# A change to a kernel

A Trainium2 kernel in raw Bass. Each change is traced through the code before it is run; then its result is given, and at the end why.

## The inputs

From the reference program:

~~~python
D_MODEL = 1024
BATCH = 1
SEQ = 256
DEPTH = 1
CHUNK = 64
EPS = 1e-6
N_BRANCH = 2
CONV_DIM = D_MODEL
CONV_WIDTH = 3
SSM_EXPAND = 2
D_SSM = SSM_EXPAND * D_MODEL
SSM_HEAD_DIM = 64
SSM_HEADS = D_SSM // SSM_HEAD_DIM
SSM_GROUPS = 8
SSM_STATE = 128
SSM_CONV_WIDTH = 4
SSM_CONV_DIM = D_SSM + 2 * SSM_GROUPS * SSM_STATE
DT_MIN = 1e-3
DT_MAX = 1e-1
D_FF = 4 * D_MODEL
N_MOD = 6
HEAD_DIM = 64
FOX_HEADS = 8
DIFF_HEADS = 4
FOX_WIDTH = FOX_HEADS * HEAD_DIM
DIFF_WIDTH = DIFF_HEADS * 2 * HEAD_DIM
MIX_WIDTH = FOX_WIDTH + DIFF_WIDTH
IN_WIDTH = 3 * FOX_WIDTH + FOX_HEADS + 3 * DIFF_WIDTH
D_FF_2 = ((8 * D_MODEL // 3 + 255) // 256) * 256
BLOCK_Q = 128
_drawn_inputs = setup_inputs
def setup_inputs(seed=0):
    out = dict(first_inputs(seed))
    for name, value in second_inputs(seed + 1).items():
        if name != "x":
            out[name + "_2"] = value
    return out
def setup_inputs(seed=0):
    import zlib
    import numpy as np
    out = dict(_drawn_inputs(seed))
    spreads = {}
    factors = {'ssm_conv_b': 8.0,
     'd_skip': 7.037,
     'ssm_norm_w': 3.275,
     'ln1_g_2': 8.0,
     'ln2_g_2': 8.0,
     'b_f_2': 8.0,
     'fox_qk_g_2': 8.0,
     'diff_qk_g_2': 8.0,
     'diff_lam_2': 3.197,
     'diff_norm_g_2': 26.428}
    for name, (base, spread) in spreads.items():
        noise = np.random.default_rng([zlib.crc32(name.encode()), seed]).standard_normal(out[name].shape)
        drawn = base * np.exp(spread * noise) if base else spread * noise
        out[name] = __import__('jax').numpy.asarray(drawn.astype(out[name].dtype))
    for name, factor in factors.items():
        out[name] = (out[name] * factor).astype(out[name].dtype)
    return out
~~~

## The kernel

This version passes the check below. Parts that the changes do not touch are left out, as marked.

~~~python
from contextlib import ExitStack
import numpy as np
import concourse.bass as bass
from concourse import mybir
F32 = mybir.dt.float32
F32R = mybir.dt.float32r
I32 = mybir.dt.int32
ALU = mybir.AluOpType
ACT = mybir.ActivationFunctionType
AX_X = mybir.AxisListType.X
P = 128
T = 256
TT = T // P
D = 1024
KB = D // P
CW = 256
NB = CW // P
DSSM = 2 * D
HEADS = 32
GROUPS = 8
HD = 64
DFF1 = 4 * D
DFF2 = 2816
EPS = 1e-6
NEG = -1.0e30
LAM_INIT = 0.2
NRAW, NHL, NACC, NF = 3, 3, 3, 4
U1, YC, YS, MG, U2, HID, U3, MX, U4, HID2 = 0, 8, 16, 32, 40, 48, 80, 88, 96, 104
class Step:
    def __init__(self, kind, j, src, kts, cols, act, kt0=0, k=0, nk=1):
        self.kind, self.j, self.src, self.kts, self.cols = kind, j, src, kts, cols
        self.act, self.kt0, self.k, self.nk = act, kt0, k, nk
        self.tokens_out = kind in ("dt", "fv", "dv", "fg")
        self.last = k == nk - 1
        self.g = None
def plan(a):
    steps = []
    def add(kind, j, w, r0, rows, c0, cols, act, kt0=0, k=0, nk=1):
        steps.append(Step(kind, j, w[r0:r0 + rows, c0:c0 + cols], rows // P, cols, act, kt0, k, nk))
    w_in = a["w_in"][0]
    GL, CB, CC, CX, Z, XBC = 0, 2 * D, 3 * D, 4 * D, 5 * D, 5 * D + DSSM
    DT = XBC + DSSM + 2 * GROUPS * P
# ... lines 43 to 66 left out
    for kind, j, c0 in (("dq", 0, 1544), ("dq", 1, 1800), ("dk", 0, 2056), ("dk", 1, 2312),
                        ("dv", 0, 2568), ("dv", 1, 2824), ("fg", 0, 1536), ("fq", 0, 0), ("fk", 0, 512),
                        ("fq", 1, 256), ("fk", 1, 768), ("fv", 0, 1024), ("fv", 1, 1280)):
# ... lines 70 to 87 left out
def build(nc, a, out):
    steps = plan(a)
    NS = len(steps)
    first = {}
    for n, s in enumerate(steps):
        first.setdefault((s.kind, s.j, s.k), n)
    start_of = {}
    for n, s in enumerate(steps):
        start_of.setdefault(s.kind, n)
    QK_ORDER = [(s.kind, s.j) for s in steps if s.kind in ("dq", "dk", "fq", "fk")]
    X0, C0, Z0, I0 = (start_of[k] for k in ("xbc", "cc", "z", "dq"))
    SCAN0 = C0 + 1
    NADA = 6 * D // CW
    ada_after = {}
    n_ada = 8
    for n in range(2, NS, 2):
        if n_ada < 2 * NADA:
            if n_ada == NADA and n < 38:
                continue
            ada_after[n] = n_ada
            n_ada += 1
    MOD1_AT, MOD2_AT = 36, max(ada_after) + 2
    stream = [("step", 0), ("step", 1)] + [("ada", n) for n in range(8)]
    for n in range(2, NS):
        stream.append(("step", n))
        if n - 2 in ada_after:
            stream.append(("ada", ada_after[n - 2]))
    for n in sorted(ada_after):
        if ("ada", ada_after[n]) not in stream:
            stream.append(("ada", ada_after[n]))
    raw_at = {item: r for r, item in enumerate(stream)}
    with ExitStack() as ctx, ExitStack() as programs:
        def sb(name, shape, dt=F32, stack=ctx):
            return stack.enter_context(nc.sbuf_tensor(name, shape, dt))
        sems = {}
        class Sems:
            def __call__(self, name):
                if name not in sems:
                    sems[name] = ctx.enter_context(nc.semaphore(name))
                return sems[name]
        S = Sems()
        raw = sb("raw", [P, NRAW, KB, CW])
# ... lines 130 to 135 left out
        cact = sb("cact", [P, 16])
        mod = sb("mod", [P, 96])
# ... lines 138 to 140 left out
        ones = sb("ones", [P, P])
# ... lines 142 to 146 left out
        eps = sb("eps", [P, 1])
        fr = sb("fr", [P, NF, T])
        stg = sb("stg", [P, 2, T + 3])
        cv = sb("cv", [P, 2, T])
        cct = sb("cct", [P, 2, T])
        gt = sb("gt", [P, 2, T])
        sq = sb("sq", [P, 4, T])
        rt = sb("rt", [P, 2, T])
        rb = sb("rb", [P, 2, T])
        seg = sb("seg", [P, 2, 3 * P])
        ex = sb("ex", [P, 2, 3 * P])
        sc = sb("sc", [P, 2, 3 * P])
        nmx = sb("nmx", [P, 2, 2])
        rs = sb("rs", [P, 2, 2])
        rr = sb("rr", [P, 2, 2])
        dtr = cct[:, :, :].rearrange("p a b -> p (a b)")[:, 0:6 * TT * HEADS]\
            .rearrange("p (a b) -> p a b", b=TT * HEADS)
        dt_sb = sb("dt_sb", [P, TT, HEADS])
        dta = sb("dta", [P, TT, HEADS])
        nac = sb("nac", [P, TT, HEADS])
        hb = sb("hb", [P, 3, HEADS])
        nega = sb("nega", [P, HEADS])
        dsk = sb("dsk", [P, HEADS // 2])
        bf = sb("bf", [P, 8])
# ... lines 171 to 198 left out
        acc = [ctx.enter_context(nc.psum_tensor(f"acc{i}", [P, 512], F32)) for i in range(NACC)]
        M0, M1, M2, M3, M4 = (ctx.enter_context(nc.psum_tensor(f"m{i}", [P, 512], F32)) for i in range(5))
        c_cols, ln_cols, ada_b = par[:, 0, 0:16], par[:, 0, 16:32], par[:, 0, 32:128]
        conv_w, norm_w, final_w = par[:, 1, 0:24], par[:, 1, 24:40], par[:, 1, 40:48]
        ln2_cols, ssm_b, qk_gain, dn_gain = par[:, 1, 48:64], par[:, 1, 64:96], par[:, 1, 96:100], par[:, 1, 100:101]
        ssm_w = par[:, 2, :]
        SH = [mod[:, 0:8], mod[:, 24:32], None, mod[:, 48:56], mod[:, 72:80]]
        SCL = [mod[:, 8:16], mod[:, 32:40], None, mod[:, 56:64], mod[:, 80:88]]
        GATE = [mod[:, 16:24], mod[:, 40:48], mod[:, 64:72], mod[:, 88:96]]
        LN = [ln_cols[:, 0:8], ln_cols[:, 8:16], None, ln2_cols[:, 0:8], ln2_cols[:, 8:16]]
        NORM_U = [U1, U2, None, U3, U4]
        NEG_LAM = small[:, 0:1]
        def dest(i):
            for base, hi, lo, n0 in ((HID2, hidh, hidl, 0), (U4, uh, ul, 0), (MX, mxh, mxl, None), (U3, uh, ul, 0),
                                     (HID, hidh, hidl, 0), (U2, uh, ul, 0), (MG, ych, ycl, 0), (YS, ysh, ysl, 0),
                                     (YC, ych, ycl, 0), (U1, uh, ul, 0)):
                if i >= base:
                    b = i - base
                    if n0 is None:
                        b = (b + 4) % 8
                    return hi[:, b, :], lo[:, b, :]
        def operands(base):
            return {U1: (uh, ul), YC: (ych, ycl), YS: (ysh, ysl), MG: (ych, ycl), U2: (uh, ul), HID: (hidh, hidl),
                    U3: (uh, ul), MX: (mxh, mxl), U4: (uh, ul), HID2: (hidh, hidl)}[base]
        def raw_of(item, s=None):
            slot = raw_at[item] % NRAW
            return raw[:, slot, 0:s.kts, 0:s.cols] if s else raw[:, slot, :, :]
        def wait_raw(eng, item):
            r = raw_at[item]
            eng.wait_ge(S(f"raw_in{r % NRAW}"), 16 * (r // NRAW + 1))
        rows = seg[:, :, :].rearrange("p a (b c) -> p (a b) c", c=P)
        N_PAR, N_VEC = 18, 5
        N_CONST = 20
        def drained(s, nb):
            i = NB * s.j + nb
            if s.kind in ("dq", "dk", "fq", "fk"):
                return "qk_raw", NB * QK_ORDER.index((s.kind, s.j)) + nb + 1
            return {
                "dt": ("dt_z", nb + 1), "fg": ("fg_z", nb + 1), "xbc": ("cv_init", i + 1), "cc": ("cc_out", i + 1),
                "cx": ("cx_in", i + 1), "cb": ("f_ready", YC + i + 1), "gc": ("gate", i + 1), "gs": ("gate", 9 + i),
                "co": ("gate_used", i + 1), "so": ("gate_used", 9 + i), "z": ("sz_done", i + 1),
                "wo": ("x_ready", KB + i + 1), "dn": ("x_ready", 2 * KB + i + 1), "o2": ("x_ready", 4 * KB + i + 1),
                "d2": ("x_ready", 5 * KB + i + 1), "up": ("relu", i + 1), "gt": ("silu_g", i + 1),
                "u2": ("f_ready", HID2 + i + 1), "dv": ("v_out", i + 1), "fv": ("v_out", 5 + i),
            }[s.kind]
        def product_of(w):
            if not 0 <= w < 16 or (w < 8 and w % 2 == 0):
                return None
            return w // 2 if w < 8 else w - 4
# ... lines 248 to 250 left out
        def wait_step(eng, n):
            if steps[n].last:
                eng.wait_ge(S("acc_ready"), steps[n].g + NB)
            else:
                eng.wait_ge(S("part_done"), unfinished[n + 1])
        def row_loads():
            st = rows
            def vec(name, n):
                ap = a[name]
                return ap[0].rearrange("(b f) -> b f", f=P) if len(ap.shape) == 2 else ap.rearrange("(b f) -> b f", f=P)
            return [
                (st[0:8, 0, :], vec("c", 8)), (st[8:16, 0, :], vec("c_2", 8)),
                (st[16:24, 0, :], vec("ln1", 8)), (st[24:32, 0, :], vec("ln2", 8)),
                (st[32:80, 0, :], vec("b_ada", 48)), (st[80:128, 0, :], vec("b_ada_2", 48)),
                (st[0:24, 1, :], a["conv_w"][0].rearrange("k (b f) -> (k b) f", f=P)),
                (st[24:40, 1, :], vec("ssm_norm_w", 16)), (st[40:48, 1, :], vec("final_norm", 8)),
                (st[48:56, 1, :], vec("ln1_g_2", 8)), (st[56:64, 1, :], vec("ln2_g_2", 8)),
                (st[64:96, 1, :], vec("ssm_conv_b", 32)),
                (st[96:98, 1, 0:HD], a["fox_qk_g_2"][0]), (st[96:98, 1, HD:P], a["fox_qk_g_2"][0]),
                (st[98:100, 1, 0:HD], a["diff_qk_g_2"][0]), (st[98:100, 1, HD:P], a["diff_qk_g_2"][0]),
                (st[100:101, 1, :], a["diff_norm_g_2"]),
                (st[:, 2, :], a["ssm_conv_w"][0].rearrange("k (b f) -> (k b) f", f=P)),
            ]
        def row_vectors():
            return [(hb[:, 0, :], a["dt_bias"].to_broadcast([P, HEADS])), (hb[:, 1, :], a["a_log"].to_broadcast([P, HEADS])),
                    (hb[:, 2, :], a["d_skip"].to_broadcast([P, HEADS])), (bf[:, :], a["b_f_2"].to_broadcast([P, 8])),
                    (lamw[:, :, :].rearrange("p a b -> p (a b)"),
                     a["diff_lam_2"].rearrange("o a b -> o (a b)").to_broadcast([P, 4 * HD]))]
        block = programs.enter_context(nc.Block())
        @block.sync
        def _(sp):
            x_tok = xdt[:, :, 0:D]
            sp.dma_start(x_tok, a["x"][0].rearrange("(a p) d -> p a d", p=P)).then_inc(S("x_in"), 16)
            sp.wait_ge(S("par_zero"), 1)
            for dst, src in row_loads():
                sp.dma_start(dst, src).then_inc(S("par_in"), 16)
            for r, item in enumerate(stream):
                if r == 1:
                    for dst, src in row_vectors():
                        sp.dma_start(dst, src).then_inc(S("vec_in"), 16)
                if r >= NRAW:
                    kind, n = stream[r - NRAW]
                    if kind == "step":
                        sp.wait_ge(S("lo_ready"), n + 1)
                    else:
                        sp.wait_ge(S("ada_used"), n + 1)
                kind, n = item
                if kind == "step":
                    s = steps[n]
                    dst, src = raw_of(item, s), s.src
                else:
                    w, c = (a["w_ada"][0], n) if n < NADA else (a["w_ada_2"][0], n - NADA)
                    dst, src = raw_of(item), w[:, c * CW:(c + 1) * CW]
                sp.dma_start(dst, src.rearrange("(k p) n -> p k n", p=P)).then_inc(S(f"raw_in{r % NRAW}"), 16)
            for b in range(KB):
                sp.wait_ge(S("out_ready"), b + 1)
                sp.dma_start(out[0].rearrange("(a p) d -> p a d", p=P)[:, :, b * P:(b + 1) * P],
                             outb[:, :, b * P:(b + 1) * P]).then_inc(S("out_done"), 16)
            sp.wait_ge(S("out_done"), 16 * KB)
        @block.gpsimd
        def _(pool):
            pool.memset(rows[:, 0:3, :], 0.0).then_inc(S("par_zero"), 1)
            pool.memset(ident[:, :], 0.0).then_inc(S("pc"), 1)
            pool.memset(ones[:, :], 1.0).then_inc(S("pc"), 1)
            pool.memset(blk64[:, :], 0.0).then_inc(S("pc"), 1)
            pool.memset(tri[:, :], 1.0).then_inc(S("pc"), 1)
# ... lines 317 to 342 left out
            def lo_part(i):
                hi, lo = dest(i)
                pool.wait_ge(S("act_hi"), i + 1)
                pool.tensor_tensor(lo, fr[:, i % NF, :], hi.bitcast(F32), ALU.subtract).then_inc(S("act_lo"), 1)
# ... lines 347 to 381 left out
                if s.kind == "o2" and s.j == 0:
                    for i in range(MX, U4):
                        lo_part(i)
                if s.kind == "gt" and s.j == 0:
                    for i in range(U4, HID2):
                        lo_part(i)
                if s.kind == "u2":
                    for nb in range(NB):
                        lo_part(HID2 + NB * s.j + nb)
        @block.scalar
        def _(act):
            def split_hi(n):
                s = steps[n]
                wait_raw(act, ("step", n))
                if n >= NHL:
                    wait_step(act, n - NHL)
                act.activation(w_hi[:, n % NHL, 0:s.kts, 0:s.cols], raw_of(("step", n), s), ACT.Copy)\
                   .then_inc(S("hi_ready"), 1)
            def hi_part(i, shift=None):
                hi, _ = dest(i)
                x = fr[:, i % NF, :]
                act.wait_ge(S("f_ready"), i + 1)
                if shift is None:
                    act.activation(hi, x, ACT.Copy).then_inc(S("act_hi"), 1)
                else:
                    act.activation(hi, x, ACT.Identity, bias=shift)
                    act.activation(x, x, ACT.Identity, bias=shift).then_inc(S("act_hi"), 1)
            def x_square(i):
                act.wait_ge(S("x_ready"), i + 1)
                if i >= 4:
                    act.wait_ge(S("xsum_done"), i - 3)
                act.activation(sq[:, i % 4, :], xT[:, i % KB, :], ACT.Square).then_inc(S("xsq"), 1)
            def x_root(n):
                act.wait_ge(S("xsum_done"), KB * (n + 1))
                act.activation(rt[:, 0, :], M4[:, 0:T], ACT.Sqrt, bias=eps[:, :], scale=1.0 / D)\
                   .then_inc(S("xroot"), 1)
            def x_norm(n):
                x_root(n)
                if NORM_U[n] is not None:
                    for b in range(KB):
                        hi_part(NORM_U[n] + b, SH[n][:, b:b + 1])
            chain = [0]
            def link(ins):
                chain[0] += 1
                ins.then_inc(S("act_chain"), 1)
                act.wait_ge(S("act_chain"), chain[0])
            def log1p_exp_parts(w, z, k):
                act.wait_ge(S(("dt_z", "fg_z")[k]), NB)
                link(act.activation(w[:, 0, :], z, ACT.Abs))
                act.activation(w[:, 1, :], w[:, 0, :], ACT.Exp, scale=-1.0).then_inc(S("sp_e"), 1)
                act.wait_ge(S("sp_w"), k + 1)
                act.activation(w[:, 3, :], w[:, 2, :], ACT.Ln).then_inc(S("sp_ln"), 1)
            act.wait_ge(S("pc"), N_CONST)
            act.wait_ge(S("par_done"), 1)
            act.activation(cact[:, :], c_cols, ACT.Silu).then_inc(S("cact"), 1)
            for i in range(KB):
                x_square(i)
            split_hi(0)
            split_hi(1)
            act.wait_ge(S("vec_in"), 16 * N_VEC)
            act.activation(nega[:, :], hb[:, 1, :], ACT.Exp).then_inc(S("nega"), 1)
            act.wait_ge(S("lam_dots"), 1)
            act.activation(small[:, 4:6], small[:, 2:4], ACT.Exp).then_inc(S("lam_exp"), 1)
            x_norm(0)
            def attn_tick(m):
                if m < 16:
                    b = m % 2
                    act.wait_ge(S("mx_done"), m + 1)
                    if m >= 2:
                        if product_of(m - 2) is None:
                            act.wait_ge(S("p_done"), m)
                        else:
                            act.wait_ge(S("tr_done"), product_of(m - 2) + 1)
                    act.activation(ex[:, b, 0:P], seg[:, b, 0:P], ACT.Exp, bias=nmx[:, b, 0:1],
                                   accum_out=rs[:, b, 0:1])
                    act.activation(ex[:, b, P:3 * P], seg[:, b, P:3 * P], ACT.Exp, bias=nmx[:, b, 1:2],
                                   accum_out=rs[:, b, 1:2]).then_inc(S("ex_done"), 1)
                c = product_of(m - 2)
                if c is not None:
                    act.wait_ge(S("tr_done"), c + 1)
                    if c >= 2:
                        act.wait_ge(S("pv_done"), c - 1)
                    act.activation(sc[:, c % 2, :], M3[:, 0:3 * P], ACT.Copy).then_inc(S("pt_done"), 1)
                c = product_of(m - 4)
                if c is not None and c < 4:
                    act.wait_ge(S("o_copied"), c + 1)
                    act.activation(sq[:, 0, :], cv[:, c % 2, :], ACT.Square).then_inc(S("osq"), 1)
                c = product_of(m - 5)
                if c is not None and c < 4:
                    act.wait_ge(S("osum"), c + 1)
                    if c:
                        act.wait_ge(S("f_ready"), MX + c)
# ... lines 474 to 480 left out
            def out_copy(b):
                act.wait_ge(S("otr_done"), b + 1)
                act.activation(outb[:, :, b * P:(b + 1) * P], (M3, M4)[b % 2][:, 0:T].rearrange("p (a c) -> p a c", c=P),
                               ACT.Copy).then_inc(S("out_ready"), 1)
            jq = 0
            for n in range(NS):
# ... lines 487 to 494 left out
                for nb in range(NB):
# ... lines 496 to 546 left out
                    if s.kind in ("fv", "dv"):
                        o = (4 * (s.kind == "dv")) * P + s.j * CW
                        act.activation(v[:, nb, o:o + CW], ps, ACT.Copy).then_inc(free, 1)
                    prev = steps[n - 1].kind if n else ""
                    if nb == 0 and prev in ("dq", "dk", "fq", "fk"):
# ... lines 552 to 557 left out
                    if X0 <= n and NB * (n - X0) + nb - 1 in range(32):
# ... lines 559 to 561 left out
                        act.wait_ge(S("conv_done"), i + 1)
                        act.activation(dst, cv[:, i % 2, :], ACT.Silu).then_inc(S("silu_done"), 1)
                    if s.kind == "cb":
                        hi_part(YC + NB * s.j + nb)
# ... lines 566 to 570 left out
                        hi_part(HID2 + NB * s.j + nb)
                    for kind, norm in (("wo", 1), ("dn", 2), ("o2", 4)):
                        if s.kind == kind and s.last:
                            x_square(KB * norm + NB * s.j + nb)
                    q = NB * (n - SCAN0) + nb
                    if 0 <= q < HEADS:
                        if q % 4 == 0:
                            g = q // 4
                            act.wait_ge(S("scores"), g + 1)
                            if g >= 2:
                                act.wait_ge(S("mul_done"), 4 * (g - 1))
                            act.activation(sc[:, g % 2, :], M3[:, 0:3 * P], ACT.Copy).then_inc(S("sc_done"), 1)
                        act.wait_ge(S("seg_done"), q + 1)
                        if q >= 2:
                            act.wait_ge(S("y_done"), q - 1)
                        act.activation(ex[:, q % 2, :], seg[:, q % 2, :], ACT.Exp).then_inc(S("exp_done"), 1)
                    if n >= I0 + 7 and NB * (n - I0 - 7) + nb < 12:
                        attn_tick(NB * (n - I0 - 7) + nb)
                if s.kind == "dt":
# ... lines 590 to 617 left out
        def _(pe):
            free = {}
            def take(bank):
                if bank in free:
                    pe.wait_ge(S(free[bank][0]), free[bank][1])
# ... lines 623 to 628 left out
            for b in range(KB):
                name, bank = (("M1", M1), ("M2", M2), ("M3", M3))[b % 3]
                take(name)
                for t in range(TT):
                    ins = pe.transpose(bank[:, t * P:(t + 1) * P], xdt[:, t, b * P:(b + 1) * P], ident[:, :])
                ins.then_inc(S("xt_done"), 1)
                free[name] = ("x_ready", b + 1)
            def x_sum(i):
                b = i % KB
                if b == 0:
                    take("M4")
                pe.wait_ge(S("xsq"), i + 1)
                pe.matmul(M4[:, 0:T], ones[:, :], sq[:, i % 4, :], start=(b == 0), stop=(b == KB - 1))\
                  .then_inc(S("xsum_done"), 1)
                if b == KB - 1:
                    free["M4"] = ("xroot", i // KB + 1)
            for i in range(KB):
                x_sum(i)
            def ada(n):
                if n == 8:
                    pe.wait_ge(S("mod_done"), 1)
                if n == NADA:
                    pe.wait_ge(S("mod_done"), 2)
                wait_raw(pe, ("ada", n))
                w = raw_of(("ada", n))
                cc = 8 * (n >= NADA)
                for nb in range(NB):
                    col = NB * n + nb
                    for k in range(KB):
                        ins = pe.matmul(M0[:, col:col + 1], w[:, k, nb * P:(nb + 1) * P], cact[:, cc + k:cc + k + 1],
                                        start=(k == 0), stop=(k == KB - 1))
                ins.then_inc(S("ada_used"), 1)
            pe.wait_ge(S("cact"), 1)
            for n in range(8):
                ada(n)
            def product(n, nb):
                s = steps[n]
                g = s.g + nb
                H, L = operands(s.act)
                out_ = acc[g % NACC]
                if nb == 0:
                    pe.wait_ge(S("lo_ready"), n + 1)
                if s.k == 0 and g >= NACC:
                    name, value = drained(*block_of[g - NACC])
                    pe.wait_ge(S(name), value)
                for kt in range(s.kts):
                    need = U4 if s.act == MX else s.act + s.kt0 + kt + 1
                    if need > seen[0]:
                        pe.wait_ge(S("act_lo"), need)
                        seen[0] = need
                    x_hi, x_lo = H[:, s.kt0 + kt, :], L[:, s.kt0 + kt, :]
                    wh, wl = w_hi[:, n % NHL, kt, 0:s.cols], w_lo[:, n % NHL, kt, 0:s.cols]
                    if s.tokens_out:
                        o = out_[:, 0:s.cols]
                        x_hi, x_lo = x_hi[:, nb * P:(nb + 1) * P], x_lo[:, nb * P:(nb + 1) * P]
                        pairs = ((x_hi, wh), (x_hi, wl), (x_lo, wh))
                    else:
                        o = out_[:, 0:T]
                        wh, wl = wh[:, nb * P:(nb + 1) * P], wl[:, nb * P:(nb + 1) * P]
                        pairs = ((wh, x_hi), (wh, x_lo), (wl, x_hi))
                    for i, (l, r) in enumerate(pairs):
                        ins = pe.matmul(o, l, r, start=(s.k == 0 and kt == 0 and i == 0),
                                        stop=(s.last and kt == s.kts - 1 and i == 2))
                if s.last:
                    ins.then_inc(S("acc_ready"), 1)
                elif nb == NB - 1:
                    ins.then_inc(S("part_done"), 1)
            seen = [0]
            block_of = [(s_, nb_) for s_ in steps if s_.k == 0 for nb_ in range(NB)]
            def scan_slot(q):
                if q % 4 == 0 and q < HEADS:
# ... lines 700 to 703 left out
                    B, C = bct[:, g, :], bct[:, GROUPS + g, :]
                    pe.matmul(M3[:, 0:T], B[:, 0:P], C, start=True, stop=True)
                    pe.matmul(M3[:, T:T + P], B[:, P:T], C[:, P:T], start=True, stop=True).then_inc(S("scores"), 1)
                    free["M3"] = ("sc_done", g + 1)
                if q < HEADS:
# ... lines 709 to 712 left out
                    pe.matmul(bank[:, P:T], dta[:, 1, q:q + 1].to_broadcast([P, P]), tri[:, 0:P], start=False,
                              stop=True).then_inc(S("bc_done"), 1)
                h = q - 2
                if 0 <= h < HEADS:
# ... lines 717 to 722 left out
                    pe.matmul(M4[o:o + HD, P:T], xdt[:, 1, h * HD:(h + 1) * HD], ex[:, h % 2, T:T + P], start=False,
                              stop=True).then_inc(S("y_done"), 1)
                    if h % 2:
                        free["M4"] = ("yadd_done", h // 2 + 1)
            def x_transpose(i):
                bank = ("M3", "M4")[i % 2]
                pe.wait_ge(S("silu_done"), 16 + i + 1)
                take(bank)
                b = (M3, M4)[i % 2]
                for t in range(TT):
                    ins = pe.transpose(b[:, t * P:(t + 1) * P], xs[:, i, t * P:(t + 1) * P], ident[:, :])
                ins.then_inc(S("xs_t"), 1)
                free[bank] = ("xdt_done", i + 1)
            def attn_tick(m):
                if m < 16:
# ... lines 738 to 751 left out
                    pe.matmul(bank[:, 0:P], q[:, 0:P], k[:, 0:P], start=True, stop=True)
                    pe.matmul(bank[:, P:3 * P], q[:, P:T], k, start=True, stop=True).then_inc(S("s_done"), 1)
                    if m >= 8:
                        f = m - 8
# ... lines 756 to 759 left out
                        pe.matmul(M0[:, P:T], lf[:, 1, f:f + 1].to_broadcast([P, P]), tri[:, 0:P], start=False,
                                  stop=True).then_inc(S("fbc_done"), 1)
                        free["M0"] = ("nb_done", f + 1)
                c = product_of(m - 2)
# ... lines 764 to 789 left out
                if c is not None and c < 4:
                    pe.wait_ge(S("osq"), c + 1)
                    take("M0")
                    pe.matmul(M0[:, 0:T], ones[:, :], sq[:, 0, :], start=True, stop=True).then_inc(S("osum"), 1)
                    free["M0"] = ("oroot", c + 1)
            def out_transpose(b):
                bank = ("M3", "M4")[b % 2]
                take(bank)
                pe.wait_ge(S("x_ready"), 5 * KB + b + 1)
                t_ = (M3, M4)[b % 2]
                for t in range(TT):
                    ins = pe.transpose(t_[:, t * P:(t + 1) * P], xT[:, b, t * P:(t + 1) * P], ident[:, :])
                ins.then_inc(S("otr_done"), 1)
                free[bank] = ("out_ready", b + 1)
            free["M0"] = ("mod_done", 3)
            jq = 0
            for n in range(NS):
                s = steps[n]
                for nb in range(NB):
                    product(n, nb)
                    if n == X0 + 2 and nb == 0:
                        pe.wait_ge(S("dta_done"), 1)
                        take("M3")
                        for t in range(TT):
                            o = M3[:, t * HEADS:(t + 1) * HEADS]
                            if t:
                                pe.matmul(o, ones[:, :], dta[:, 0, :], start=True, stop=False)
                            ins = pe.matmul(o, tri[:, 0:P], dta[:, t, :], start=(t == 0), stop=True)
                        ins.then_inc(S("ac_done"), 1)
                        free["M3"] = ("nac_done", 1)
                    slot = NB * (n - X0) + nb
# ... lines 821 to 829 left out
                    if nb == 0 and n and steps[n - 1].kind in ("dq", "dk", "fq", "fk"):
# ... lines 831 to 834 left out
                        jq += 1
                        ins.then_inc(S("qsum_done"), 1)
                        free["M0"] = ("qroot", jq)
                    if n >= I0 + 7 and NB * (n - I0 - 7) + nb < 12:
# ... lines 839 to 841 left out
                    if s.kind == "fq" and s.j == 0 and nb == 1:
                        pe.wait_ge(S("lf_done"), 1)
                        take("M0")
                        for t in range(TT):
# ... lines 846 to 848 left out
                            ins = pe.matmul(o, tri[:, 0:P], lf[:, t, :], start=(t == 0), stop=True)
                        ins.then_inc(S("fc_done"), 1)
                        free["M0"] = ("fcum_done", 1)
                zs = n - Z0
                if 1 <= zs < 9:
                    take("M3")
                    pe.wait_ge(S("zsq"), NB * zs)
                    for i in range(NB):
                        ins = pe.matmul(M3[:, 0:T], ones[:, :], sq[:, 2 * (zs % 2) + i, :], start=(i == 0), stop=(i == 1))
                    ins.then_inc(S("zsum_done"), 1)
                    free["M3"] = ("zroot", zs)
                if n in ada_after:
                    ada(ada_after[n])
                if s.kind == "wo" and s.j == 3:
                    x_sum(2 * KB - 1)
                if s.kind == "dn" and s.j == 3 and s.last:
                    x_sum(3 * KB - 2)
                    x_sum(3 * KB - 1)
                    for b in range(KB):
                        x_sum(3 * KB + b)
                if s.kind == "fv" and s.j == 1:
                    for m in range(12, 21):
# ... lines 871 to 876 left out
        def _(dve):
            chain = [0]
            def link(ins):
                chain[0] += 1
                ins.then_inc(S("dve_chain"), 1)
                dve.wait_ge(S("dve_chain"), chain[0])
            def split_lo(n):
                s = steps[n]
                dve.wait_ge(S("hi_ready"), n + 1)
                hi, lo = (w[:, n % NHL, 0:s.kts, 0:s.cols] for w in (w_hi, w_lo))
                dve.tensor_tensor(lo, raw_of(("step", n), s), hi.bitcast(F32), ALU.subtract).then_inc(S("lo_ready"), 1)
            def f_slot(i):
                if i >= NF:
                    dve.wait_ge(S("act_lo"), i - NF + 1)
                return fr[:, i % NF, :]
            def take_mod(n, c0, c1):
                dve.wait_ge(S("ada_used"), c1 // NB)
                dve.tensor_tensor(mod[:, c0:c1], M0[:, c0:c1], ada_b[:, c0:c1], ALU.add).then_inc(S("mod_done"), 1)
            def make_gain(n):
                link(dve.scalar_tensor_tensor(gain[:, n, :], SCL[n], 1.0, LN[n], ALU.add, ALU.mult))
            def x_norm(n):
                dve.wait_ge(S("xroot"), n + 1)
                link(dve.reciprocal(rb[:, 0, :], rt[:, 0, :]))
                for b in range(KB):
                    if NORM_U[n] is None:
                        dve.scalar_tensor_tensor(xT[:, b, :], xT[:, b, :], final_w[:, b:b + 1], rb[:, 0, :], ALU.mult,
                                                 ALU.mult).then_inc(S("x_ready"), 1)
                    else:
                        i = NORM_U[n] + b
                        dve.scalar_tensor_tensor(f_slot(i), xT[:, b, :], gain[:, n, b:b + 1], rb[:, 0, :], ALU.mult,
                                                 ALU.mult).then_inc(S("f_ready"), 1)
            def softplus(w, z, k, sign):
                dve.wait_ge(S("sp_e"), k + 1)
                link(dve.tensor_scalar(w[:, 2, :], w[:, 1, :], 1.0, None, ALU.add))
                dve.tensor_scalar(w[:, 4, :], w[:, 2, :], -1.0, None, ALU.add).then_inc(S("sp_w"), 1)
                dve.wait_ge(S("sp_w"), k + 1)
                link(dve.tensor_tensor(w[:, 4, :], w[:, 1, :], w[:, 4, :], ALU.subtract))
                link(dve.reciprocal(w[:, 0, :], w[:, 2, :]))
                link(dve.tensor_tensor(w[:, 4, :], w[:, 4, :], w[:, 0, :], ALU.mult))
                dve.wait_ge(S("sp_ln"), k + 1)
                link(dve.tensor_tensor(w[:, 4, :], w[:, 4, :], w[:, 3, :], ALU.add))
                link(dve.tensor_scalar(w[:, 0, :], z, sign, 0.0, ALU.mult, ALU.max))
                link(dve.tensor_tensor(w[:, 4, :], w[:, 4, :], w[:, 0, :], ALU.add))
            dve.wait_ge(S("pc"), N_CONST)
            dve.wait_ge(S("par_t"), 3)
            for i, bank in enumerate((M1, M2, M3)):
                ins = dve.tensor_copy(par[:, i, :], bank[:, 0:P])
            ins.then_inc(S("par_done"), 1)
            for b in range(KB):
                dve.wait_ge(S("xt_done"), b + 1)
                dve.tensor_copy(xT[:, b, :], (M1, M2, M3)[b % 3][:, 0:T]).then_inc(S("x_ready"), 1)
            dve.wait_ge(S("vec_in"), 16 * N_VEC)
            link(dve.tensor_tensor(lamw[:, 0, :], lamw[:, 0, :], lamw[:, 1, :], ALU.mult))
            link(dve.tensor_tensor(lamw[:, 2, :], lamw[:, 2, :], lamw[:, 3, :], ALU.mult))
            dve.tensor_reduce(small[:, 2:3], lamw[:, 0, :], AX_X, ALU.add)
            dve.tensor_reduce(small[:, 3:4], lamw[:, 2, :], AX_X, ALU.add).then_inc(S("lam_dots"), 1)
            split_lo(0)
            split_lo(1)
            dve.wait_ge(S("par_done"), 1)
            link(dve.tensor_scalar(small[:, 6:7], qk_gain[:, 0:1], HD ** -0.5, None, ALU.mult))
            link(dve.tensor_scalar(small[:, 7:8], qk_gain[:, 2:3], HD ** -0.5, None, ALU.mult))
            link(dve.tensor_scalar(small[:, 8:9], dn_gain, 1.0 - LAM_INIT, None, ALU.mult))
            dve.wait_ge(S("lam_exp"), 1)
            link(dve.tensor_tensor(small[:, 1:2], small[:, 5:6], small[:, 4:5], ALU.subtract))
            link(dve.tensor_scalar(small[:, 0:1], small[:, 1:2], -LAM_INIT, None, ALU.add))
            for half in range(2):
                link(dve.tensor_copy(dsk[half * HD:(half + 1) * HD, :], hb[half * HD:(half + 1) * HD, 2, half:HEADS:2]))
            dve.wait_ge(S("nega"), 1)
            link(dve.tensor_scalar(nega[:, :], nega[:, :], -1.0, None, ALU.mult))
            take_mod(0, 0, 16)
            dve.wait_ge(S("mod_done"), 1)
            make_gain(0)
            x_norm(0)
            def seg_slot(q):
                if q < HEADS:
                    bank = (M1, M2)[q % 2]
                    dve.wait_ge(S("bc_done"), q + 1)
                    if q >= 2:
                        dve.wait_ge(S("exp_done"), q - 1)
# ... lines 956 to 959 left out
                if q >= 3 and q % 2:
                    p = (q - 3) // 2
                    dve.wait_ge(S("y_done"), 2 * p + 2)
                    dve.scalar_tensor_tensor(xs[:, p, :], xs[:, p, :], dsk[:, p:p + 1], M4[:, 0:T], ALU.mult,
                                             ALU.add).then_inc(S("yadd_done"), 1)
            def attn_tick(m):
# ... lines 966 to 988 left out
                if m < 16:
                    b = m % 2
                    bank = (M1, M2)[b]
                    L = seg[:, b, :]
# ... lines 993 to 1007 left out
                    dve.tensor_reduce(nmx[:, b, 0:1], L[:, 0:P], AX_X, ALU.max, negate=True)
                    dve.tensor_reduce(nmx[:, b, 1:2], L[:, P:3 * P], AX_X, ALU.max, negate=True).then_inc(S("mx_done"), 1)
                c = product_of(m - 4)
                if c is not None and c < 4:
                    dve.wait_ge(S("pv_done"), c + 1)
                    dve.tensor_copy(cv[:, c % 2, :], M4[:, 0:T]).then_inc(S("o_copied"), 1)
                if c is not None and c >= 4 and c % 2:
                    dve.wait_ge(S("pv_done"), c + 1)
                    dve.tensor_copy(f_slot(MX + 4 + (c - 4) // 2), M4[:, 0:T]).then_inc(S("f_ready"), 1)
            def link_l(ins, m):
                ins.then_inc(S("l_done"), 1)
                dve.wait_ge(S("l_done"), m + 1)
            jq = 0
            for n in range(NS):
                s = steps[n]
                if n + 2 < NS:
                    split_lo(n + 2)
                if n == MOD1_AT:
                    take_mod(1, 16, 48)
                    dve.wait_ge(S("mod_done"), 2)
                    make_gain(1)
                if n == MOD2_AT:
                    take_mod(2, 48, 96)
                    dve.wait_ge(S("mod_done"), 3)
                    make_gain(3)
                    make_gain(4)
                for nb in range(NB):
                    bank = acc[(s.g + nb) % NACC]
                    ps, free = bank[:, 0:T], S(drained(s, nb)[0])
                    ready = lambda: dve.wait_ge(S("acc_ready"), s.g + nb + 1)
                    if s.kind == "dt":
                        ready()
                        dve.tensor_tensor(dtr[:, 0, nb * HEADS:(nb + 1) * HEADS], bank[:, 0:HEADS], hb[:, 0, :],
                                          ALU.add).then_inc(free, 1)
                    if s.kind == "fg":
                        ready()
                        dve.tensor_tensor(dtr[:, 0, nb * 8:(nb + 1) * 8], bank[:, 0:8], bf[:, :], ALU.add).then_inc(free, 1)
                    if s.kind == "xbc":
# ... lines 1046 to 1049 left out
                        for tap in (2, 1, 0):
# ... lines 1051 to 1053 left out
                            if tap:
                                link(ins)
                        ins.then_inc(S("conv_done"), 1)
                    slot = NB * (n - X0) + nb
                    if 18 <= slot < 34:
# ... lines 1059 to 1126 left out
                    if s.kind == "fq" and s.j == 0 and nb == 1:
                        dve.wait_ge(S("fc_done"), 1)
                        dve.tensor_copy(fcum[:, :, :].rearrange("p a b -> p (a b)"), M0[:, 0:16]).then_inc(S("fcum_done"), 1)
                    if n == X0 + 2 and nb == 0:
                        dve.wait_ge(S("ac_done"), 1)
# ... lines 1132 to 1142 left out
                                      ALU.mult).then_inc(S("lf_done"), 1)
                zs = n - Z0
                if 2 <= zs < 10:
                    dve.wait_ge(S("zroot"), zs - 1)
                    link(dve.reciprocal(rb[:, 0, :], rt[:, 0, :]))
                    for nb in range(NB):
                        b = NB * (zs - 2) + nb
                        dve.scalar_tensor_tensor(f_slot(YS + b), xs[:, b, :], norm_w[:, b:b + 1], rb[:, 0, :], ALU.mult,
                                                 ALU.mult).then_inc(S("f_ready"), 1)
                if s.kind == "wo" and s.j == 3:
                    x_norm(1)
                if s.kind == "dn" and s.j == 3 and s.last:
                    x_norm(2)
                    x_norm(3)
                if s.kind == "fv" and s.j == 1:
                    for m in range(12, 21):
                        attn_tick(m)
                if s.kind == "o2" and s.j == 3:
                    x_norm(4)
_INS = ["x", "c", "w_ada", "b_ada", "ln1", "ln2", "w_in", "conv_w", "ssm_conv_w", "ssm_conv_b", "dt_bias", "a_log",
# ... lines 1163 to 1165 left out
def kernel(**inputs):
# ... lines 1167 to 1172 left out
    for name in _INS:
        x = _np.ascontiguousarray(inputs[name])
        arrays[f"in_{name}"] = x
        args[name] = nc.dram_tensor(f"in_{name}", x.shape, _mybir.dt.from_np(x.dtype), kind="ExternalInput").ap()
    out = nc.dram_tensor("out", (1, T, D), F32, kind="ExternalOutput").ap()
# ... lines 1178 to 1181 left out
~~~

## The check

Each version is built for the chip and then run in the instruction-level simulator with its race detector on. The run must end, and the outputs must be finite and agree with the reference within bounds. A version can fail by a data race, a semaphore race, a deadlock, NaN or inf, wrong values, a read of memory that it has not written, or a refusal by the build. The simulator fills memory that was never written with NaN and refuses most reads of bytes that still belong to an earlier tile.

## Change 1, to the kernel above

~~~diff
--- before.py
+++ after.py
@@ -97,25 +97,19 @@
     QK_ORDER = [(s.kind, s.j) for s in steps if s.kind in ("dq", "dk", "fq", "fk")]
     X0, C0, Z0, I0 = (start_of[k] for k in ("xbc", "cc", "z", "dq"))
     SCAN0 = C0 + 1
-    NADA = 6 * D // CW
-    ada_after = {}
-    n_ada = 8
-    for n in range(2, NS, 2):
-        if n_ada < 2 * NADA:
-            if n_ada == NADA and n < 38:
-                continue
-            ada_after[n] = n_ada
-            n_ada += 1
-    MOD1_AT, MOD2_AT = 36, max(ada_after) + 2
-    stream = [("step", 0), ("step", 1)] + [("ada", n) for n in range(8)]
+    NA0 = 2 * D // CW
+    NCOL = 12 * KB - NB * NA0
+    XCOL = 2 * KB
+    col_step = [1 + m if m < XCOL else SCAN0 + 17 + m - XCOL for m in range(NCOL)]
+    col_at = {n: m for m, n in enumerate(col_step)}
+    MOD1_AT, MOD2_AT, MOD3_AT = (col_step[c - NB * NA0 - 1] + 4 for c in (48, 64, 96))
+    stream = [("step", 0), ("step", 1)] + [("ada", n) for n in range(NA0)]
     for n in range(2, NS):
         stream.append(("step", n))
-        if n - 2 in ada_after:
-            stream.append(("ada", ada_after[n - 2]))
-    for n in sorted(ada_after):
-        if ("ada", ada_after[n]) not in stream:
-            stream.append(("ada", ada_after[n]))
-    raw_at = {item: r for r, item in enumerate(stream)}
+        if n - 4 in col_at:
+            stream.append(("col", col_at[n - 4]))
+    raw_stream = [item for item in stream if item[0] != "col"]
+    raw_at = {item: r for r, item in enumerate(raw_stream)}
     with ExitStack() as ctx, ExitStack() as programs:
         def sb(name, shape, dt=F32, stack=ctx):
             return stack.enter_context(nc.sbuf_tensor(name, shape, dt))
@@ -153,9 +147,10 @@
         sq = sb("sq", [P, 4, T])
         rt = sb("rt", [P, 2, T])
         rb = sb("rb", [P, 2, T])
-        seg = sb("seg", [P, 2, 3 * P])
-        ex = sb("ex", [P, 2, 3 * P])
-        sc = sb("sc", [P, 2, 3 * P])
+        maps = sb("maps", [P, 3 * 2 * 3 * P])
+        seg, ex, sc = (maps[:, i * 6 * P:(i + 1) * 6 * P].rearrange("p (a b) -> p a b", b=3 * P) for i in range(3))
+        colw = maps[:, 0:2 * KB * P].rearrange("p (s k c) -> p s k c", s=2, c=P)
+        cols = maps[:, 2 * KB * P:(2 * KB + 2) * P].rearrange("p (s c) -> p s c", c=P)
         nmx = sb("nmx", [P, 2, 2])
         rs = sb("rs", [P, 2, 2])
         rr = sb("rr", [P, 2, 2])
@@ -208,6 +203,8 @@
         LN = [ln_cols[:, 0:8], ln_cols[:, 8:16], None, ln2_cols[:, 0:8], ln2_cols[:, 8:16]]
         NORM_U = [U1, U2, None, U3, U4]
         NEG_LAM = small[:, 0:1]
+        def mod_bank(col):
+            return M0 if col < NB * NA0 + XCOL else M1
         def dest(i):
             for base, hi, lo, n0 in ((HID2, hidh, hidl, 0), (U4, uh, ul, 0), (MX, mxh, mxl, None), (U3, uh, ul, 0),
                                      (HID, hidh, hidl, 0), (U2, uh, ul, 0), (MG, ych, ycl, 0), (YS, ysh, ysl, 0),
@@ -284,23 +281,34 @@
             sp.wait_ge(S("par_zero"), 1)
             for dst, src in row_loads():
                 sp.dma_start(dst, src).then_inc(S("par_in"), 16)
-            for r, item in enumerate(stream):
+            for item in stream:
+                kind, n = item
+                if kind == "col":
+                    if n == 0:
+                        sp.wait_ge(S("par_done"), 1)
+                    elif n == XCOL:
+                        sp.wait_ge(S("y_done"), HEADS)
+                    if n >= 2:
+                        sp.wait_ge(S("col_sum"), n - 1)
+                    w, c = (a["w_ada"][0], n + NB * NA0) if n + NB * NA0 < 48 else (a["w_ada_2"][0], n + NB * NA0 - 48)
+                    sp.dma_start(colw[:, n % 2, :, :], w[:, c * P:(c + 1) * P].rearrange("(k p) n -> p k n", p=P))\
+                      .then_inc(S(f"col_in{n % 2}"), 16)
+                    continue
+                r = raw_at[item]
                 if r == 1:
                     for dst, src in row_vectors():
                         sp.dma_start(dst, src).then_inc(S("vec_in"), 16)
                 if r >= NRAW:
-                    kind, n = stream[r - NRAW]
-                    if kind == "step":
-                        sp.wait_ge(S("lo_ready"), n + 1)
+                    before, b = raw_stream[r - NRAW]
+                    if before == "step":
+                        sp.wait_ge(S("lo_ready"), b + 1)
                     else:
-                        sp.wait_ge(S("ada_used"), n + 1)
-                kind, n = item
+                        sp.wait_ge(S("ada_used"), b + 1)
                 if kind == "step":
                     s = steps[n]
                     dst, src = raw_of(item, s), s.src
                 else:
-                    w, c = (a["w_ada"][0], n) if n < NADA else (a["w_ada_2"][0], n - NADA)
-                    dst, src = raw_of(item), w[:, c * CW:(c + 1) * CW]
+                    dst, src = raw_of(item), a["w_ada"][0][:, n * CW:(n + 1) * CW]
                 sp.dma_start(dst, src.rearrange("(k p) n -> p k n", p=P)).then_inc(S(f"raw_in{r % NRAW}"), 16)
             for b in range(KB):
                 sp.wait_ge(S("out_ready"), b + 1)
@@ -388,6 +396,14 @@
                 if s.kind == "u2":
                     for nb in range(NB):
                         lo_part(HID2 + NB * s.j + nb)
+                if n in col_at:
+                    m = col_at[n]
+                    cc = 8 * (m + NB * NA0 >= 48)
+                    pool.wait_ge(S("cact"), 1)
+                    pool.wait_ge(S(f"col_in{m % 2}"), 16 * (m // 2 + 1))
+                    pool.tensor_tensor(colw[:, m % 2, :, :], colw[:, m % 2, :, :],
+                                       cact[:, cc:cc + KB].unsqueeze(2).to_broadcast([P, KB, P]), ALU.mult)\
+                        .then_inc(S("col_mul"), 1)
         @block.scalar
         def _(act):
             def split_hi(n):
@@ -447,6 +463,8 @@
                 if m < 16:
                     b = m % 2
                     act.wait_ge(S("mx_done"), m + 1)
+                    if m == 0:
+                        act.wait_ge(S("col_sum"), NCOL)
                     if m >= 2:
                         if product_of(m - 2) is None:
                             act.wait_ge(S("p_done"), m)
@@ -461,6 +479,8 @@
                     act.wait_ge(S("tr_done"), c + 1)
                     if c >= 2:
                         act.wait_ge(S("pv_done"), c - 1)
+                    else:
+                        act.wait_ge(S("col_used"), NCOL)
                     act.activation(sc[:, c % 2, :], M3[:, 0:3 * P], ACT.Copy).then_inc(S("pt_done"), 1)
                 c = product_of(m - 4)
                 if c is not None and c < 4:
@@ -577,6 +597,8 @@
                         if q % 4 == 0:
                             g = q // 4
                             act.wait_ge(S("scores"), g + 1)
+                            if g == 0:
+                                act.wait_ge(S("col_used"), XCOL)
                             if g >= 2:
                                 act.wait_ge(S("mul_done"), 4 * (g - 1))
                             act.activation(sc[:, g % 2, :], M3[:, 0:3 * P], ACT.Copy).then_inc(S("sc_done"), 1)
@@ -645,21 +667,21 @@
             for i in range(KB):
                 x_sum(i)
             def ada(n):
-                if n == 8:
-                    pe.wait_ge(S("mod_done"), 1)
-                if n == NADA:
-                    pe.wait_ge(S("mod_done"), 2)
                 wait_raw(pe, ("ada", n))
                 w = raw_of(("ada", n))
-                cc = 8 * (n >= NADA)
                 for nb in range(NB):
                     col = NB * n + nb
                     for k in range(KB):
-                        ins = pe.matmul(M0[:, col:col + 1], w[:, k, nb * P:(nb + 1) * P], cact[:, cc + k:cc + k + 1],
+                        ins = pe.matmul(M0[:, col:col + 1], w[:, k, nb * P:(nb + 1) * P], cact[:, k:k + 1],
                                         start=(k == 0), stop=(k == KB - 1))
                 ins.then_inc(S("ada_used"), 1)
+            def ada_column(m):
+                col = m + NB * NA0
+                pe.wait_ge(S("col_sum"), m + 1)
+                pe.matmul(mod_bank(col)[:, col:col + 1], cols[:, m % 2, :], ones[:, 0:1], start=True, stop=True)\
+                  .then_inc(S("col_used"), 1)
             pe.wait_ge(S("cact"), 1)
-            for n in range(8):
+            for n in range(NA0):
                 ada(n)
             def product(n, nb):
                 s = steps[n]
@@ -801,7 +823,7 @@
                     ins = pe.transpose(t_[:, t * P:(t + 1) * P], xT[:, b, t * P:(t + 1) * P], ident[:, :])
                 ins.then_inc(S("otr_done"), 1)
                 free[bank] = ("out_ready", b + 1)
-            free["M0"] = ("mod_done", 3)
+            free["M0"] = ("mod_done", 2)
             jq = 0
             for n in range(NS):
                 s = steps[n]
@@ -857,8 +879,8 @@
                         ins = pe.matmul(M3[:, 0:T], ones[:, :], sq[:, 2 * (zs % 2) + i, :], start=(i == 0), stop=(i == 1))
                     ins.then_inc(S("zsum_done"), 1)
                     free["M3"] = ("zroot", zs)
-                if n in ada_after:
-                    ada(ada_after[n])
+                if n - 2 in col_at:
+                    ada_column(col_at[n - 2])
                 if s.kind == "wo" and s.j == 3:
                     x_sum(2 * KB - 1)
                 if s.kind == "dn" and s.j == 3 and s.last:
@@ -889,9 +911,13 @@
                 if i >= NF:
                     dve.wait_ge(S("act_lo"), i - NF + 1)
                 return fr[:, i % NF, :]
-            def take_mod(n, c0, c1):
-                dve.wait_ge(S("ada_used"), c1 // NB)
-                dve.tensor_tensor(mod[:, c0:c1], M0[:, c0:c1], ada_b[:, c0:c1], ALU.add).then_inc(S("mod_done"), 1)
+            def take_mod(c0, c1):
+                if c1 <= NB * NA0:
+                    dve.wait_ge(S("ada_used"), NA0)
+                else:
+                    dve.wait_ge(S("col_used"), c1 - NB * NA0)
+                dve.tensor_tensor(mod[:, c0:c1], mod_bank(c0)[:, c0:c1], ada_b[:, c0:c1], ALU.add)\
+                   .then_inc(S("mod_done"), 1)
             def make_gain(n):
                 link(dve.scalar_tensor_tensor(gain[:, n, :], SCL[n], 1.0, LN[n], ALU.add, ALU.mult))
             def x_norm(n):
@@ -943,7 +969,7 @@
                 link(dve.tensor_copy(dsk[half * HD:(half + 1) * HD, :], hb[half * HD:(half + 1) * HD, 2, half:HEADS:2]))
             dve.wait_ge(S("nega"), 1)
             link(dve.tensor_scalar(nega[:, :], nega[:, :], -1.0, None, ALU.mult))
-            take_mod(0, 0, 16)
+            take_mod(0, NB * NA0)
             dve.wait_ge(S("mod_done"), 1)
             make_gain(0)
             x_norm(0)
@@ -1023,13 +1049,17 @@
                 if n + 2 < NS:
                     split_lo(n + 2)
                 if n == MOD1_AT:
-                    take_mod(1, 16, 48)
-                    dve.wait_ge(S("mod_done"), 2)
+                    take_mod(NB * NA0, NB * NA0 + XCOL)
+                    take_mod(NB * NA0 + XCOL, 48)
+                    dve.wait_ge(S("mod_done"), 3)
                     make_gain(1)
                 if n == MOD2_AT:
-                    take_mod(2, 48, 96)
-                    dve.wait_ge(S("mod_done"), 3)
+                    take_mod(48, 64)
+                    dve.wait_ge(S("mod_done"), 4)
                     make_gain(3)
+                if n == MOD3_AT:
+                    take_mod(64, 96)
+                    dve.wait_ge(S("mod_done"), 5)
                     make_gain(4)
                 for nb in range(NB):
                     bank = acc[(s.g + nb) % NACC]
@@ -1149,6 +1179,13 @@
                         b = NB * (zs - 2) + nb
                         dve.scalar_tensor_tensor(f_slot(YS + b), xs[:, b, :], norm_w[:, b:b + 1], rb[:, 0, :], ALU.mult,
                                                  ALU.mult).then_inc(S("f_ready"), 1)
+                if n - 1 in col_at:
+                    m = col_at[n - 1]
+                    dve.wait_ge(S("col_mul"), m + 1)
+                    if m >= 2:
+                        dve.wait_ge(S("col_used"), m - 1)
+                    dve.tensor_reduce(cols[:, m % 2, :], colw[:, m % 2, :, :].rearrange("p k c -> p c k"), AX_X,
+                                      ALU.add).then_inc(S("col_sum"), 1)
                 if s.kind == "wo" and s.j == 3:
                     x_norm(1)
                 if s.kind == "dn" and s.j == 3 and s.last:
~~~

### Trace

1. The diff in order.
   - Steps and stream: `ada_after` goes. `col_step`, `col_at`, `MOD3_AT` and `raw_stream` arrive, and `MOD1_AT` and `MOD2_AT` are redefined.
   - SBUF: `maps` holds `seg`, `ex`, `sc`, and `colw`/`cols` overlay it.
   - `mod_bank`: columns below 32 go to M0, the others to M1.
   - SP: column loads with `par_done`, `y_done` and `col_sum` waits, on `col_in0/1`.
   - Pool: multiply in `colw`, signalling `col_mul`.
   - ACT: waits on `col_sum` and `col_used` before writes to `ex` and `sc`.
   - PE: `ada` loses its two `mod_done` waits, `ada_column` is new, and `free["M0"]` becomes `mod_done` 2.
   - DVE: `take_mod` is split into more calls, and a reduce into `cols` signals `col_sum`.

2. Step numbers. The body of `plan` is partly left out, so counts come from widths, `CW=256` and at most 8 k-tiles per step. dt 1, xbc 16, cc, cx and cb 4 each, z 8, gc and gs 4 each make 45. co 4, so 4×2, wo 4 make 61. up 16 and dn 4×4 make 93. The tail dq0, dq1, dk0, dk1, dv0, dv1, fg, fq0, ... is printed, so fq0 is `I0 + 7`, about 100. If dt and xbc come first, C0=17 and SCAN0=18. Then `col_step` is 1..16 for m=0..15 and 35..98 for m=16..79. The takes fall at 50+4=54, 66+4=70 and 98+4=102.

3. Space and overlay. `maps` has 2304 floats, as the three old buffers had. Slot 0 of `colw` is 0:1024, slot 1 is 1024:2048, and `cols` is 2048:2304. `seg` is 0:768, `ex` 768:1536, `sc` 1536:2304. There is no growth.

4. Can column 0's load hit `rows`? SP waits `par_done` 1, which follows DVE's copies of the transposed rows, so the transposes have read `rows`. This closes. Can the first group overlap the scan? The reduce of m=15 is on DVE at step 17, and DVE's `seg` writes from step 18 wait `bc_done`, which PE gives after `ada_column(14)` waited `col_sum` 15. ACT's `ex` follows `seg_done`, and the first `sc` copy waits `col_used` 16. At m=16 SP waits `y_done` 32, the last reader of `ex`. Closed by those waits.

5. Ring of two: m=2's load waits `col_sum` 1, so slot 0 has been reduced. `cols` slot reuse waits `col_used` m-1: for m=2 the value is 1, which means column 0 was read. Pool waits 16·(m//2+1) on `col_in{m%2}`: m=78 gives 640, after 40 loads. Only one load per slot is in flight, so no count mixes.

6. Does it deadlock? Column m is loaded after the load of step `col_step+4`, whose raw slot needs `lo_ready` of an earlier step, issued by DVE at about `col_step-1`. Pool multiplies at `col_step`, DVE reduces one step later, PE uses it two steps later. The take at DVE 54 needs `col_used` 32, given at PE step 52. The take at 102 needs 80, given at PE step 100. No cycle shows.

7. Operands. Pool's multiply is SBUF only, with a zero-step broadcast of `cact`. The DVE reduce reads a permuted free pattern with dim 0 kept as partitions. `ada_column` contracts `cols` with `ones[:, 0:1]`, giving the sum over partitions. Each is legal.

8. M0. Can `ada_column(0)` write column 16 while DVE reads M0[:,0:16]? It waits `col_sum` 1, issued by DVE at step 2, after `take_mod(0, 16)`. The DVE queue is strict FIFO and `mod_done` 1 was waited for in between, so it is ordered. The later `take_mod(16, 32)` waits for `col_used` 32, beyond every M0 column, and the next M0 user takes on `mod_done` 2. M0 closes.

9. M1 at the step 54 take. DVE waits `col_used` 32 and reads M1[:,32:48]. What keeps PE from writing column 48 then? `ada_column(32)` runs at PE step 51+2=53 and waits only `col_sum` 33. DVE gave that at step 52, and `col_sum` 34 at the end of step 53, both ahead of the take. The old `pe.wait_ge(S("mod_done"), ...)` lines inside `ada` are gone. PE may therefore write columns 48 and 49 of M1 while DVE reads columns 32:48 of the same bank and all four quadrants. The Trainium skill's PSUM page says an overlap of two engines on one bank and quadrant is a collision even at disjoint columns, and that guards must be by bank. `col_used` orders the take only after column 47; nothing holds the following matmuls. The take at 70 has the same gap: `ada_column(48)` at PE step 69 needs `col_sum` 49, given at DVE step 68.

10. M1 at the attention. PE `attn_tick(0)` runs at step 100, nb=0, and writes `bank[:, 0:P]` and `bank[:, P:3 * P]`, where DVE names the m=0 bank M1. Its take lines are left out, but the printed diff sets no `free["M1"]` from `mod_done`. `take_mod(64, 96)` comes only at DVE step 102, so on PE's queue the logits land over columns 64:96 first, and the later matmul for m=79 (column 95) lands at the end of PE step 100.

11. Is that last write ordered with DVE's tick 0, which reads M1 for the logits? `ada_column(79)` waits `col_sum` 80, given at the end of DVE step 99, before tick 0 on DVE. Tick 0 on DVE waits for the PE score matmuls, not for column 95. So PE's write of M1[:,95] and DVE's read of M1[:,0:384] touch the same bytes unordered. PE tick 1 uses M2, and the `fc_done` work between uses M0; the printed lines there give no wait on tick 0's read of M1.

12. Values. By DVE step 102 the take reads logits instead of the modulation for GATE[2], SH[4], SCL[4] and GATE[3]. PE's tick 4 in the same step can also overwrite M1 during that read, since `mod_done` 5 is not awaited by PE. Wrong values would follow, but only later than the conflicts of steps 9 and 11.

13. The remaining ACT waits, `col_sum` 80 before `ex` and `col_used` 80 before `sc`, protect the overlay in the attention. DVE's `seg` write of tick 0 waits for the PE score matmuls (`s_done`), which PE issues after `ada_column(78)` waited `col_sum` 79, so the last reduce of slot 0 is covered. These close.

14. Weighing. The SBUF overlay and rings hold. The fault is M1: column matmuls run against DVE's take at step 54, then the tick 0 overlap at step 100 on the same bytes. The first is an unordered PSUM bank conflict, met before any wrong result is compared. Reliance on the counted I0 affects steps 10 to 13; step 9 needs only relative step numbers. The forecast is a data race on M1, with wrong values behind it.

Verdict before the run: it fails with a data race (chance of passing: 4 in 100).

### Result

The version failed with a data race.

~~~text
PsumBankConflict: PSUM bank conflict (core 0): DVE READ(m1) and the earlier PE WRITE(m1) both use PSUM bank 4, partitions 0-31, and nothing orders them: the earlier instruction is PE instruction #2975 and engine DVE is only synchronized with PE instructions through #2974.
Prior Instruction I-6357 :  PE Matmult wait:S[col_sum]>=33 out=[dt.float32@m1_set+48:[[512, 128], [1, 1]]] in=[dt.float32@ones_set:[[128, 128], [1, 1]], dt.float32@maps_set+2048:[[2304, 128], [1, 128]]] start_tensor_calc=True stop_tensor_calc=True tile_size=(128, 128) tile_position=(0, 0)  update:S[col_used]++1
Current Instruction I-12314 : DVE TensorTensor wait:S[col_used]>=32 out=[dt.float32@mod_set+32:[[96, 128], [1, 16]]] in=[dt.float32@m1_set+32:[[512, 128], [1, 16]], dt.float32@par_set+64:[[384, 128], [1, 16]]] op=AluOpType.add  update:S[mod_done]++1
~~~

## Why change 1 failed

Another version passed the same check. Against the failing version:

~~~diff
--- before.py
+++ after.py
@@ -102,7 +102,7 @@
     XCOL = 2 * KB
     col_step = [1 + m if m < XCOL else SCAN0 + 17 + m - XCOL for m in range(NCOL)]
     col_at = {n: m for m, n in enumerate(col_step)}
-    MOD1_AT, MOD2_AT, MOD3_AT = (col_step[c - NB * NA0 - 1] + 4 for c in (48, 64, 96))
+    MOD1_AT, MOD2_AT, MOD3_AT = (col_step[c - NB * NA0 - 1] + 3 for c in (48, 64, 96))
     stream = [("step", 0), ("step", 1)] + [("ada", n) for n in range(NA0)]
     for n in range(2, NS):
         stream.append(("step", n))
@@ -204,7 +204,7 @@
         NORM_U = [U1, U2, None, U3, U4]
         NEG_LAM = small[:, 0:1]
         def mod_bank(col):
-            return M0 if col < NB * NA0 + XCOL else M1
+            return M0 if col < NB * NA0 + XCOL else M1 if col < 48 else M2 if col < 64 else M3
         def dest(i):
             for base, hi, lo, n0 in ((HID2, hidh, hidl, 0), (U4, uh, ul, 0), (MX, mxh, mxl, None), (U3, uh, ul, 0),
                                      (HID, hidh, hidl, 0), (U2, uh, ul, 0), (MG, ych, ycl, 0), (YS, ysh, ysl, 0),
@@ -677,7 +677,12 @@
                 ins.then_inc(S("ada_used"), 1)
             def ada_column(m):
                 col = m + NB * NA0
+                if m == 0:
+                    pe.wait_ge(S("mod_done"), 1)
                 pe.wait_ge(S("col_sum"), m + 1)
+                if col == 64:
+                    take("M3")
+                    free["M3"] = ("mod_done", 5)
                 pe.matmul(mod_bank(col)[:, col:col + 1], cols[:, m % 2, :], ones[:, 0:1], start=True, stop=True)\
                   .then_inc(S("col_used"), 1)
             pe.wait_ge(S("cact"), 1)
~~~

The deciding rule, from the PSUM page and the message alike: PE and DVE accesses to one bank and quadrant must be ordered, even at disjoint columns. The code breaks it in M1.

`take_mod(NB * NA0 + XCOL, 48)` reads M1 columns 32 to 47 after `col_used` 32. The next column, m=32, is column 48, also in M1. `pe.wait_ge(S("col_sum"), m + 1)` asks for 33. `col_step[32]` is 51, so DVE gives that count at step 52, before the take at 54, and PE may write column 48 at step 53. Nothing makes that write wait for the take, and count 32 does not cover it. The message shows exactly these: `m1_set+48` behind `col_sum` 33, `m1_set+32` behind `col_used` 32. In the passing kernel `ada` waited for `mod_done` 1 at n=8 and 2 at `NADA`.

The repair's `mod_bank` puts columns 48 to 63 in M2 and later ones in M3, so neither take shares a bank with the following columns. The real overlap is gone, not merely unreported. `free["M3"] = ("mod_done", 5)` guards M3. The change to `+ 3` alone would leave the pair unordered, since `col_sum` 33 still precedes step 53.

On a chip the overlap depends on timing, but the page documents collisions and wrong reads, so harm is possible.

The trace in hindsight. Step 9 decided it: it names the take at 54, column 48 and `col_sum` 33, as the message does. One step is false. Step 8 says `take_mod(16, 32)` "waits for `col_used` 32"; the code gives 32 - 16 = 16, which still covers all 16 M0 columns, so the closing stands. Its later gap at the take of 70 follows the same pattern and was not run. The second fault, in steps 10 to 12, was also not run and rests on left-out `attn_tick` lines. The passing version likely lacks it: M1 then holds only columns 32 to 47, and 64 to 95 lie in M3 behind `mod_done` 5. Step 2's absolute numbers depend on left-out parts of `plan`; the failing pair needs only relative ones.

To carry over. When a change removes a wait on the PSUM reader and spreads the matmuls over many steps, check that PE's next write to the same bank waits for each read, not only that the read waits for earlier writes; disjoint columns do not help.
